# A change to a kernel

A Trainium2 kernel in raw Bass. Each change is traced through the code before it is run; then its result is given, and at the end why.

## The inputs

From the reference program:

~~~python
D_MODEL = 1024
BATCH = 1
SEQ = 256
DEPTH = 2
N_META = 16
N_MIXERS = 2
N_A_LAYERS = (DEPTH + 1) // 2
N_B_LAYERS = DEPTH // 2
DA_HEADS = 8
DA_HEAD_DIM = D_MODEL // (2 * DA_HEADS)
DA_V_DIM = 2 * DA_HEAD_DIM
Q_BLOCK = 128
SUBLN_EPS = 1e-5
RW_HEAD_DIM = 64
RW_HEADS = D_MODEL // RW_HEAD_DIM
RW_DECAY_LORA = 64
RW_AAA_LORA = 64
RW_GATE_LORA = 160
RW_N_MIX = 6
RW_LNX_EPS = 64e-5
D_FF = 2816
N_EXPERTS = 8
TOP_K = 2
D_FF_EXPERT = 3584
LN_EPS = 1e-5
DEEPNORM_ALPHA = (2.0 * DEPTH) ** 0.25
DEEPNORM_BETA = (8.0 * DEPTH) ** -0.25
N_EVEN = (DEPTH + 1) // 2
N_ODD = DEPTH // 2
MLA_HEADS = 8
MLA_Q_RANK = 384
MLA_KV_RANK = 256
MLA_NOPE = 64
MLA_ROPE = 32
MLA_V = 64
MLA_QK = MLA_NOPE + MLA_ROPE
RET_HEADS = 8
RET_DK = 64
RET_DV = 64
RET_CHUNK = 128
RET_DECAY_BASE = 5.0
GLA_HEADS = 4
GLA_DK = 128
GLA_DV = 256
GLA_GATE_RANK = 16
GLA_TAU = 16.0
GLA_CHUNK = 64
CONV_W = 3
ROPE_THETA = 10000.0
EPS = 1e-6
EVEN_OUT = MLA_HEADS * MLA_V + RET_HEADS * RET_DV
def setup_inputs(seed=0):
    out = dict(first_inputs(seed))
    for name, value in second_inputs(seed + 1).items():
        if name != "x":
            out[name + "_2"] = value
    return out
def setup_inputs(seed=0):
    import zlib
    import numpy as np
    out = dict(_drawn_inputs(seed))
    spreads = {}
    factors = {'attn_lam_k2': 5.596,
     'attn_subln_g': 2.674,
     'rw_k_k': 3.286,
     'rw_lnx_g': 3.473,
     'rw_lnx_b': 3.015,
     'mla_q_norm_2': 8.0,
     'mla_kv_norm_2': 8.0,
     'mla_q_head_norm_2': 8.0,
     'mla_k_head_norm_2': 8.0,
     'ret_out_norm_2': 18.808,
     'mix_norm_odd_2': 2.926,
     'gla_b_gate_fwd_2': 3.871,
     'gla_b_gate_bwd_2': 3.927,
     'gla_out_norm_2': 19.209,
     'ffn_conv_b_2': 13.97,
     'ffn_norm_2': 8.0}
    for name, (base, spread) in spreads.items():
        noise = np.random.default_rng([zlib.crc32(name.encode()), seed]).standard_normal(out[name].shape)
        drawn = base * np.exp(spread * noise) if base else spread * noise
        out[name] = __import__('jax').numpy.asarray(drawn.astype(out[name].dtype))
    for name, factor in factors.items():
        out[name] = (out[name] * factor).astype(out[name].dtype)
    return out
~~~

## The kernel

This version passes the check below. Parts that the changes do not touch are left out, as marked.

~~~python
import numpy as np
import concourse.bass as bass
from concourse import mybir
from contextlib import ExitStack, nullcontext
D, T0, T1, C, C0 = 1024, 272, 256, 64, 16
FF, FE, NE = 2816, 3584, 8
ALPHA = float(4.0 ** 0.25)
LAM_INIT = 0.8 - 0.6 * float(np.exp(0.0))
BW = 3072
RING = 3
SLOTS = 2
PIECE = 1024
# ... lines 13 to 185 left out
def scan_consts():
    f = np.float32
    s, t = (np.arange(128) % 64)[:, None], np.arange(64)[None, :]
    c = [("gm0", 2 * C, lambda _: np.concatenate([s < t[:, 0:C], s <= t[:, 0:C]], axis=1).astype(f)),
         ("gm1", 2 * C, lambda _: np.concatenate([s > t[:, 0:C], s >= t[:, 0:C]], axis=1).astype(f)),
         ("id2", 64, lambda _: (s == t).astype(f)),
         ("rows", 8, lambda _: np.concatenate([s < n for n in (C, C0) * 4], axis=1).astype(f))]
    for lv in range(6):
        def level(a, b, lv=lv):
# ... lines 195 to 198 left out
    at0[[0, *range(C0, T0, C)]] = 0
    at1 = np.ones(T0, f)
    at1[::C] = 0
# ... lines 202 to 242 left out
class Counting:
    def step(self, *args, **kw):
        return self
    wait_ge = then_inc = matmul = transpose = tensor_tensor = tensor_scalar = scalar_tensor_tensor = step
    tensor_copy = memset = tensor_reduce = reciprocal = copy_predicated = tensor_tensor_scan = step
    activation = dma_start = nop = step
# ... lines 249 to 274 left out
    high, low, slot, before = {}, {}, {}, {}
# ... lines 276 to 325 left out
def build(nc, x_d, ws_d, par_d, con_d, dis_d, scn_d, rel_d, ow_d, moe_d, pos_d, out_d):
# ... lines 327 to 330 left out
    with ctx:
# ... lines 332 to 364 left out
        ps_t = ctx.enter_context(nc.psum_tensor("ps", [128, 8, 512], fp32))
# ... lines 366 to 436 left out
        class Parts:
            def __init__(self, name, s, n, T, step, off=0):
                self.name, self.step, self.T, self.off = name, step, T, off
                self.hf, self.lf = xh[s], xl[s]
                self.h, self.l = (v[s][:, off:off + n * T].rearrange("p (n t) -> p n t", n=n) for v in (xh, xl))
            def ready(self, k):
                return dv["low", self.name, k - k % self.step]
# ... lines 444 to 457 left out
        def warm_pe(w, e, key, n):
            b, free = psum.take(("warm", key))
            w.wait_ge(*free, IN_CON)
            def fill(n):
                for _ in range(n):
                    e.matmul(PS[:, b, 0:256], con("o1024"), con_t[:, WARM:WARM + 256], start=True, stop=True)
            fill(n)
            return fill
        def linear_tile_pe(w, e, name, n, i, x, T, *begin, rows=128, fill=None, each=0):
# ... lines 467 to 470 left out
            for k in range(nk):
                if n == 0:
                    if fill and k and k % x.step == 0:
                        fill(each)
# ... lines 475 to 479 left out
        def linear_pe(w, e, name, x, T, *begin, rows=128, fill=None, each=0):
            for n, i in enumerate(tiles[name]):
                linear_tile_pe(w, e, name, n, i, x, T, *begin, rows=rows, fill=fill, each=each)
# ... lines 483 to 507 left out
        def residual_pe(w, e, name, x, T, key, src, fill=None, each=0):
# ... lines 509 to 511 left out
            for n, i in enumerate(tiles[name]):
# ... lines 513 to 517 left out
                linear_tile_pe(w, e, name, n, i, x, T, fill=fill, each=each)
# ... lines 519 to 521 left out
            warm_pe(w, e, (key, "centring"), 2)
# ... lines 523 to 529 left out
        def layer_norm_dve(w, e, key, src, dst, small, T, x, then=None):
# ... lines 531 to 596 left out
        def staged(n, stages):
            for step in range(n + stages - 1):
                for j in range(stages - 1, -1, -1):
                    if 0 <= step - j < n:
                        yield j, step - j
        WARM = cc["o128"][0]
        X = cut(xt, 0, 8, T0)
# ... lines 604 to 632 left out
        def attention_pe(w, e):
# ... lines 634 to 685 left out
            warm_pe(w, e, "sub scale", 6)
# ... lines 687 to 855 left out
        def ffn_pe(w, e):
            linear_pe(w, e, "ffn_gu", x_ffn, T0, fill=warm_pe(w, e, "ln00", 11), each=3)
# ... lines 858 to 908 left out
        WHOLE = [(c0, C) for c0 in range(C0, T0, C)]
# ... lines 910 to 933 left out
        def project_pe(w, e):
            fill = warm_pe(w, e, "ln01", 15)
            for m in range(2):
                linear_pe(w, e, f"rkv{m}", x_mix[m], T0, fill=None if m else fill, each=2)
# ... lines 938 to 995 left out
        def project_dve(w, e):
# ... lines 997 to 1003 left out
            def step(m, k):
# ... lines 1005 to 1009 left out
            for m in range(2):
                for n, i in enumerate(tiles[f"rkv{m}"]):
                    split_low(w, e, i)
                    step(m + 1, n)
                step(m + 1, 8)
# ... lines 1015 to 1074 left out
        class Direction:
            def __init__(self, n, t, o):
# ... lines 1077 to 1084 left out
                self.G = tile(16, 2 * C)
# ... lines 1086 to 1095 left out
                self.x_side, self.y_side = (1, 0) if n == 0 else (0, 1)
        dirs = [Direction(0, ring_flat, BW + 256), Direction(1, arena, tail_o)]
        HEADS = [(i + 4 * x, p) for i in range(4) for x in range(2) for p in range(2)]
        STRAIGHT = [(i, p) for i in range(8) for p in range(2)]
        SAME = [(i, p) for i, p in HEADS if i // 4 != p]
        OTHER = [(i, p) for i, p in HEADS if i // 4 == p]
        TILES = [i + 4 * x for i in range(4) for x in range(2)]
        def own(p, n=64):
            return slice(64 * p, 64 * p + n)
        def part(j, i, n=64):
            return own(j ^ (i // 4), n)
        def g_slot(i, p):
            return 8 * (i // 2 % 2) + 4 * p + 2 * (i // 4) + i % 2
        def y_slot(i, p):
            return 4 * p + i % 4
        def bank(b, i):
            return b + i // 4
        def col(i, n=64):
            return slice(64 * (i % 4), 64 * (i % 4) + n)
        def side(v, lv, s):
            m = 2 ** lv
            if len(v.shape) == 2:
                return v.rearrange("q (b s m) -> q b s m", s=2, m=m)[:, :, s, :]
            return v.rearrange("q i (b s m) -> q i b s m", s=2, m=m)[:, :, :, s, :]
        def halves(v, lv):
            return v.rearrange("q (i b m) -> q i b m", i=8, m=2 ** lv)
        def spread(v, lv):
            return v.rearrange("q x (i t) -> q (x i) t", i=4)[:, :, 0:32].rearrange("q i (b m) -> q i b m", m=2 ** lv)
        def level_mask(name, lv, s, n=8):
            m = side(sn(f"{name}{lv}").bitcast(u32), lv, s)
            return m[:, None, :, :].broadcast_to([128, n, 32 // 2 ** lv, 2 ** lv])
        def eights(b, n=64):
            return PS[:, b:b + 2, 0:256].rearrange("q x (i t) -> q x i t", i=4)[:, :, :, 0:n]
        def pairs(v):
            return v.rearrange("q (x i) t -> q x i t", x=2)
        def fours(v, lv):
            return v.rearrange("q x (i b m) -> q x i b m", i=4, m=2 ** lv)
        PREPARE, LEAD = 6, 6
        VV, va1, gate = KK, HW, Rr
        oc, nw = columns(out_weights())
        ow = cut(Kr.rearrange("p a t -> p (a t)"), 0, nw)
        BEFORE_GATES = 28
        def wo(name, k):
            return ow[:, oc[name][0] + 128 * k:oc[name][0] + 128 * k + 128]
        def streams(steps, bonus, late):
            runs = [steps(n) for n in range(2)]
            for _ in range(LEAD):
                next(late, None)
                next(runs[0])
            next(runs[1])
            for _ in range(PREPARE - 2):
                next(runs[1])
                next(runs[0])
            next(runs[1])
            runs.append(bonus())
            while runs:
                runs = [g for g in runs if next(g, "end") != "end"]
        def y_first(n, c0):
            return (c0 < 144) == (n == 0)
        def levels(cn):
            return 6 if cn == C else 4
        def window(d, j, i, c0):
            a = j * AB + i * T0 + c0
            return d.flat[:, a:a + 64]
        def scan_pe(w, e):
            w.wait_ge(ac["project"], IN_SCN)
            def steps(n):
                d = dirs[n]
                for hf in range(2):
                    for name, src in (("w2", HW), ("a2", HA)):
                        for i in range(4):
                            b, free = psum.take((name, n, hf, i))
                            w.wait_ge(*free)
                            c = 128 * (4 * hf + i)
                            e.matmul(PS[:, b, 0:T0], sn(name)[64 * n:64 * n + 64, c:c + 128], src[64 * n:64 * n + 64, :], start=True, stop=True).then_inc(
                                *pe.on(name, n, hf, i))
                        yield
                yield
                if n == 0:
                    warm_pe(w, e, "decays", 12)
                yield
                warm_pe(w, e, ("prepared", n), 10)
                w.wait_ge(dv["prepared", n, 1], IN_CON)
# ... lines 1179 to 1184 stand in the diff
                        for i, p in HEADS:
                            if i // 2 % 2 == q:
                                x = 128 * (g_slot(i, p) % 4)
                                for j in range(2):
                                    out = PS[part(j, i), b + p, x:x + 2 * C].rearrange("s (r t) -> s r t", r=2)
                                    if cn == C:
                                        last = e.matmul(out, window(d, j, i, c0)[own(p)], d.AR[own(p), :, i, cs], start=True, stop=True)
                                    else:
                                        last = e.matmul(out[:, 0, 0:cn], window(d, j, i, c0)[own(p)], d.AR[own(p), 0, i, cs], start=True, stop=True)
                        last.then_inc(*pe.on("G", *u, q))
                        if q == 0:
                            b, free = psum.take(("Vt", *u))
                            w.wait_ge(*free)
                            for i in TILES:
                                x = 128 * (i % 4)
                                last = e.matmul(PS[part(1, i), b, x:x + 128], Vr[:, i, c0:c0 + 64], con("ident"), start=True, stop=True)
                            last.then_inc(*pe.on("Vt", *u))
                        yield
                    b, free = psum.take(("Ut", *u), 2)
                    w.wait_ge(*free)
                    for i, p in HEADS:
                        last = e.matmul(PS[part(0, i, cn), b + p, col(i, cn)], d.AR[own(p), 0, i, cs], d.BK[own(p), 0, i, cs], start=True, stop=True)
                    last.then_inc(*pe.on("Ut", *u))
                    b, free = psum.take(("BKt", *u), 2)
                    w.wait_ge(*free)
                    for j in range(2):
                        for i in TILES:
# ... lines 1212 to 1217 stand in the diff
                        w.wait_ge(*free, dv["Y", *u, lv - 1])
                        for i, p in HEADS:
# ... lines 1220 to 1225 stand in the diff
                            b, free = psum.take(("Y", *u, lv), 2)
                            w.wait_ge(*free)
                            for i, p in HEADS:
                                last = e.matmul(spread(PS[part(0, i), b:b + 2, :], lv)[:, y_slot(i, p)], d.X[own(p, cn), i, :],
                                                side(d.T[own(p, cn), i, :], lv, d.y_side), start=True, stop=True)
                            last.then_inc(*pe.on("Y", *u, lv))
                        b, free = psum.take(("X", *u, lv), 2)
                        w.wait_ge(*free)
# ... lines 1234 to 1239 stand in the diff
                    for i, p in HEADS:
                        last = e.matmul(PS[own(p, cn), bank(b, i), col(i)], d.G[part(1, i, cn), g_slot(i, p), 0:cn], d.NV[part(1, i, cn), 2 * i + p, :], start=i % 4 == 0, stop=not ci and i % 4 == 3)
                    if ci:
                        last.then_inc(*pe.on())
                        across = pe.now()
                        w.wait_ge(dv["S", n, ci - 1])
                        for i, p in SAME + OTHER:
                            if (i, p) == OTHER[0]:
                                w.wait_ge(across)
                            last = e.matmul(PS[own(p, cn), bank(b, i), col(i)], d.AR[own(p), 0, i, cs], d.S[own(p), i, :], start=False, stop=i % 4 == 3)
                    last.then_inc(*pe.on("Z", *u))
                    yield
                    b, free = psum.take(("N", *u), 2)
                    w.wait_ge(*free, ac["Z", *u], dv["X", *u, levels(cn) - 1])
                    for i, p in HEADS:
                        last = e.matmul(PS[part(0, i), b + p, col(i)], d.X[own(p, cn), i, :], d.Z[own(p, cn), i, :], start=True, stop=True)
                    last.then_inc(*pe.on("N", *u))
                    yield
                    if ci < d.last:
                        b, free = psum.take(("S", *u), 2)
                        w.wait_ge(*free)
                    if cn == C:
                        by, free = psum.take(("y", *u), 2)
                        w.wait_ge(*free)
                    if ci:
                        for i, p in STRAIGHT:
                            last = e.matmul(PS[own(p), bank(by, i), col(i, cn)], d.S[own(p), i, :], d.AR[own(p), 1, i, cs], start=i % 4 == 0, stop=False)
                        last.then_inc(*pe.on())
                        straight = pe.now()
                    w.wait_ge(ac["N", *u])
                    if ci < d.last:
                        w.wait_ge(ac["BKt", *u])
                        for i, p in STRAIGHT:
                            last = e.matmul(PS[own(p), bank(b, i), col(i)], d.BKt[:, i, p, :], d.NV[:, 2 * i + p, :], start=i % 4 == 0, stop=i % 4 == 3)
                        last.then_inc(*pe.on("S", *u))
                        yield
                    if cn < C:
                        continue
                    if ci:
                        w.wait_ge(straight)
                    for i, p in STRAIGHT:
                        last = e.matmul(PS[own(p), bank(by, i), col(i, cn)], d.NV[:, 2 * i + p, :], d.G[:, g_slot(i, p), C:C + cn], start=not ci and i % 4 == 0, stop=i % 4 == 3)
                    last.then_inc(*pe.on("y", *u))
                    yield
            def bonus():
                for k in range(8):
                    for n in range(2):
                        b, free = psum.take(("out a", n, k))
                        w.wait_ge(*free)
                        e.matmul(PS[:, b, 0:T0], sn("a2")[64 * n:64 * n + 64, 128 * k:128 * k + 128], HA[64 * n:64 * n + 64, :], start=True, stop=True).then_inc(
                            *pe.on("out a", n, k))
                    yield
                    if k:
                        colsum_pe(w, e, ("quad", k - 1), "blk", VV[:, k - 1:k, :], 1, T0, dv["quad", k - 1])
                    for _ in range(3):
                        yield
                yield
                colsum_pe(w, e, ("quad", 7), "blk", VV[:, 7:8, :], 1, T0, dv["quad", 7])
                for _ in range(BEFORE_GATES):
                    yield
                for k in range(8):
                    b, free = psum.take(("gate", k))
                    w.wait_ge(*free, IN_OW)
                    e.matmul(PS[:, b, 0:T0], wo("g2", k), HG, start=True, stop=False)
                    e.matmul(PS[:, b, 0:T0], wo("g2b", k)[0:32, :], HG2[0:32, :], start=False, stop=True).then_inc(*pe.on("rwkv gate", k))
                    yield
            streams(steps, bonus, late_pe(w, e))
            pe.mark("scan")
        lam_w = -float(np.exp(-0.5))
        def scan_act(w, e):
            w.wait_ge(IN_SCN, IN_PAR)
            def steps(n):
                d = dirs[n]
                for hf in range(2):
                    d0 = slice(4 * hf, 4 * hf + 4)
                    t1, t2 = d.t1[hf], d.t2[hf]
                    for name, dst, bias in (("w2", t1, f"w0{n}"), ("a2", t2, f"a0{n}")):
                        for i in range(4):
                            w.wait_ge(pe[name, n, hf, i])
                            e.activation(dst[:, i, :], PS[:, psum[name, n, hf, i], 0:T0], ACT.Sigmoid, bias=par(bias)[:, 4 * hf + i:4 * hf + i + 1]).then_inc(
# ... lines 1320 to 1341 left out
                for ci, (c0, cn) in enumerate(d.chunks):
                    u = (n, ci)
                    w.wait_ge(pe["Vt", *u])
                    real = sn("rows")[:, int(cn < C):int(cn < C) + 1]
# ... lines 1346 to 1356 left out
                    for lv in range(1, levels(cn)):
# ... lines 1358 to 1377 left out
                    if cn < C:
                        continue
                    if y_first(n, c0):
                        w.wait_ge(pe["y", *u])
                        e.activation(pairs(Yb[:, :, c0:c0 + cn]), eights(psum["y", *u], cn), ACT.Copy).then_inc(*ac.on("y", c0))
# ... lines 1383 to 1406 left out
        def scan_dve(w, e):
# ... lines 1408 to 1411 left out
            def steps(n):
                d = dirs[n]
                for hf in range(2):
# ... lines 1415 to 1428 left out
                    e.tensor_tensor(K, K, Kr[:, d0, :], MUL).then_inc(*dv.on("keys", n, hf))
                    yield
                for hf in range(2):
# ... lines 1432 to 1434 left out
                    def split(v):
                        return v[:, :, C0:T0].rearrange("q i (c t) -> q i c t", t=C)
                    w.wait_ge(ac["decay", n, hf])
                    here, past, first = (slice(1, T0), slice(0, T0 - 1), 0) if n == 0 else (slice(0, T0 - 1), slice(1, T0), C - 1)
                    if n == 0:
                        e.tensor_copy(d.PC[:, d0, 0:1], R[:, :, C0 - 1:C0]).then_inc(*dv.on())
                    e.tensor_copy(d.PC[:, d0, 1:5], split(R)[:, :, :, C - 1 - first]).then_inc(*dv.on())
# ... lines 1442 to 1452 left out
                for ci, (c0, cn) in enumerate(d.chunks):
                    u = (n, ci)
                    for q in range(2):
                        b = psum["G", *u, q]
                        w.wait_ge(pe["G", *u, q])
                        z = 2 * C if cn == C else cn
# ... lines 1459 to 1464 left out
                    m = sn(f"{d.y_level}0")[:, 0:cn].bitcast(u32)
                    e.copy_predicated(pairs(d.Y[:, :, 0:cn]), m[:, None, None, :].broadcast_to([128, 2, 4, cn]), eights(b, cn)).then_inc(*dv.on("Y", *u, 0))
                    psum.gone["Ut", *u] = [dv.now()]
                    m = sn(f"{d.x_level}0")[:, d.x_side:cn:2].bitcast(u32)[:, None, None, :].broadcast_to([128, 2, 2, cn // 2])
                    g = d.G.rearrange("s (q k) t -> s q k t", q=2)
                    for x in range(2):
                        for p in range(2):
                            k = g_slot(4 * x, p)
                            e.copy_predicated(d.X[own(p), 4 * x:4 * x + 4, d.x_side:cn:2].rearrange("s (q i) t -> s q i t", q=2), m[own(x)], g[own(x), :, k:k + 2, d.x_side:cn:2]).then_inc(*dv.on())
                    dv.mark("X", *u, 0)
                    yield
                    for lv in range(1, levels(cn)):
                        yield
                        if lv < levels(cn) - 1:
# ... lines 1479 to 1489 left out
                    if ci < d.last:
                        b = psum["S", *u]
                        c = 1 + c0 // C if cn == C else 0
# ... lines 1493 to 1498 left out
                            e.tensor_tensor(d.S, d.S, decay, MUL).then_inc(*dv.on("S", *u))
                        else:
                            e.tensor_tensor(pairs(d.S), eights(b), pairs(decay), MUL).then_inc(*dv.on("S", *u))
                            psum.gone["S", *u] = [dv.now()]
                        yield
                    if cn < C:
                        continue
                    if not y_first(n, c0):
                        b = psum["y", *u]
                        w.wait_ge(pe["y", *u], ac["y", c0])
                        y = Yb[:, :, c0:c0 + cn]
                        e.tensor_tensor(pairs(y), pairs(y), eights(b, cn), ADD).then_inc(*dv.on())
# ... lines 1511 to 1549 left out
        def out_pe(w, e):
# ... lines 1551 to 1561 left out
            warm_pe(w, e, "y scale", 7)
# ... lines 1563 to 1568 left out
            residual_pe(w, e, "rw_o", x_ro, T0, "ln10", Rr, fill=warm_pe(w, e, "rw_o", 0), each=1)
# ... lines 1570 to 1622 left out
        T = T1
# ... lines 1624 to 1637 left out
        iota, before, ones = (m_con[:, mc[n][0]:mc[n][0] + 128] for n in ("iota", "lt", "ones"))
# ... lines 1639 to 1680 left out
        def router_pe(w, e):
# ... lines 1682 to 1688 left out
            warm_pe(w, e, "router", 7)
# ... lines 1690 to 1701 left out
            warm_pe(w, e, "places", 3)
# ... lines 1703 to 1709 left out
            warm_pe(w, e, "gathered", 6)
# ... lines 1711 to 1720 left out
            warm_pe(w, e, "routed", 7)
# ... lines 1722 to 1759 left out
                e.tensor_tensor(g2[:, j], g2[:, j], con("before").rearrange("p (e j) -> p e j", e=8), MUL).then_inc(*dv.on())
# ... lines 1761 to 2067 left out
        def moe_end_pe(w, e):
            w.wait_ge(*bar("experts"))
            warm_pe(w, e, "experts", 12)
# ... lines 2071 to 2242 left out
        def even_pe(w, e):
            for n, i in enumerate(tiles["e_c"]):
# ... lines 2245 to 2247 left out
                if n == 2:
                    warm_pe(w, e, "e_c", 9)
# ... lines 2250 to 2264 left out
            for j in range(2):
                for q in range(2):
                    b, free = psum.take(("ret turned", j, q))
                    w.wait_ge(*free, po["keys and queries"])
# ... lines 2269 to 2271 left out
            for a in ("q", "k"):
                M = heads[a][0]
                warm_pe(w, e, ("heads", a), 9 if a == "q" else 11)
# ... lines 2275 to 2332 left out
            warm_pe(w, e, "ret squares", 1)
# ... lines 2334 to 2339 left out
            warm_pe(w, e, "ret scales", 5)
# ... lines 2341 to 2482 left out
        def even_dve(w, e):
# ... lines 2484 to 2616 left out
            def distances(g):
                D = Dt[g % 3]
# ... lines 2619 to 2659 left out
        def even_pool(w, e):
# ... lines 2661 to 2664 left out
            po.mark("keys and queries")
# ... lines 2666 to 2803 left out
        def odd_pe(w, e):
# ... lines 2805 to 2828 left out
            for n in range(2):
# ... lines 2830 to 2838 left out
                for j in range(2):
                    b, free = psum.take(("keys turned", n, j))
# ... lines 2841 to 2843 left out
                    last.then_inc(*pe.on("keys turned", n, j))
# ... lines 2845 to 2849 left out
            def state(i):
                w.wait_ge(*([dv["gla state", i - 1]] if i > 1 else [ac["gla state"]] if i else [*free, ac["keys turned", 1, 1]]))
# ... lines 2852 to 2888 left out
            warm_pe(w, e, "gla scales", 4)
# ... lines 2890 to 2894 left out
            warm_pe(w, e, "o_o", 4)
            linear_pe(w, e, "o_o", x_oo, T)
            pe.mark("odd")
        def odd_act(w, e):
# ... lines 2899 to 2955 left out
            for n in range(2):
                for j in range(2):
                    w.wait_ge(pe["keys turned", n, j])
                    e.activation(KDTs[n][:, j, :], PS[:, psum["keys turned", n, j], :], ACT.Copy).then_inc(*ac.on("keys turned", n, j))
                    psum.gone["keys turned", n, j] = [ac.now()]
# ... lines 2961 to 3244 left out
~~~

## The check

Each version is built for the chip and then run in the instruction-level simulator with its race detector on. The run must end, and the outputs must be finite and agree with the reference within bounds. A version can fail by a data race, a semaphore race, a deadlock, NaN or inf, wrong values, a read of memory that it has not written, or a refusal by the build. The simulator fills memory that was never written with NaN and refuses most reads of bytes that still belong to an earlier tile.

## Change 1, to the kernel above

~~~diff
--- before.py
+++ after.py
@@ -1179,6 +1179,9 @@
                 for ci, (c0, cn) in enumerate(d.chunks):
                     u = (n, ci)
                     cs = slice(c0, c0 + cn)
+                    def thin(*step):
+                        if cn < C:
+                            warm_pe(w, e, ("short chunk", *step), 3)
                     for q in range(2):
                         b, free = psum.take(("G", *u, q), 2)
                         w.wait_ge(*free)
@@ -1212,6 +1215,7 @@
                             x = 128 * (i % 4)
                             last = e.matmul(PS[part(j, i), bank(b, i), x:x + 128], window(d, j, i, c0), con("ident"), start=True, stop=True)
                     last.then_inc(*pe.on("BKt", *u))
+                    thin("keys")
                     yield
                     for lv in range(1, levels(cn)):
                         b, free = psum.take(("T", *u, lv), 2)
@@ -1220,6 +1224,7 @@
                             last = e.matmul(fours(PS[own(p, cn), b:b + 2, 0:128], lv)[:, i // 4, i % 4], d.G[part(0, i, cn), g_slot(i, p), 0:cn],
                                             side(d.Y[part(0, i, cn), y_slot(i, p), :], lv, d.y_side), start=True, stop=True)
                         last.then_inc(*pe.on("T", *u, lv))
+                        thin("T", lv)
                         yield
                         w.wait_ge(ac["T", *u, lv], dv["X", *u, lv - 1])
                         if lv < levels(cn) - 1:
@@ -1234,6 +1239,7 @@
                         for i, p in HEADS:
                             last = e.matmul(spread(PS[own(p), b:b + 2, :], lv)[:, i], d.T[own(p, cn), i, :], side(d.X[own(p, cn), i, :], lv, d.x_side), start=True, stop=True)
                         last.then_inc(*pe.on("X", *u, lv))
+                        thin("X", lv)
                         yield
                     b, free = psum.take(("Z", *u), 2)
                     w.wait_ge(*free, ac["Vt", *u])
~~~

### Trace

1. The diff, in order.
 - Hunk 1 defines `thin(*step)` inside `scan_pe`'s chunk loop. When `cn < C` it calls `warm_pe` with key `("short chunk", *step)` and count 3.
 - Hunk 2 calls `thin("keys")` after the `BKt` increment, before the yield.
 - Hunk 3 calls `thin("T", lv)` after the `T` increment.
 - Hunk 4 calls `thin("X", lv)` after the `X` increment.
 - Each call takes one PSUM bank, waits on `*free, IN_CON`, and issues three 256-column matmuls. No `then_inc` is added, and no SBUF is allocated.

2. Does the closure see the right `cn`? `thin` is redefined on every trip and called only in that trip. `cn` is a local of one `steps(n)` generator, so the other direction cannot rebind it. `w` and `e` come from `scan_pe`. Every call follows the definition, so all names resolve.

3. How many calls take effect? `levels(16)` is 4, so `lv` runs 1, 2, 3. One short chunk gives keys, T1, X1, T2, X2, T3, X3: seven banks and 21 matmuls. A 64-column chunk gives none.

4. Can two directions use one key, since `n` is absent from it? The `Direction` lines that fill `chunks` are left out. The printed hints point to direction 0 alone: `if n == 0: e.tensor_copy(d.PC[:, d0, 0:1], ...)` fills the slot that `c = ... else 0` selects for the short chunk, while direction 1 gets only columns 1 to 4. Within direction 0 the seven keys differ from each other and from `("prepared", n)` and `"decays"`. No printed consumer looks up `psum["warm", ...]`.

5. Are the operands legal and written? `con("o1024")` and `con_t[:, WARM:WARM + 256]` are the operands of every other warm-up, and `IN_CON` is waited on inside `warm_pe`. The output is `PS[:, b, 0:256]`, which is 1024 bytes of a 2 KiB bank. Each matmul uses `start=True, stop=True`, so nothing accumulates on old data.

6. Can the fill overwrite a live tile? `start=True` clears written-bits across its bank, so an open accumulation there would be lost. The bank comes from `psum.take`, and `w.wait_ge(*free, IN_CON)` precedes the matmuls. Open groups in this loop are `Z` and `y`. In the short chunk `ci` is 0, `Z` is taken after the last `thin`, and `y` is not taken because `cn < C`. Direction 1 starts later and has six levels in its first chunk, so its first `y` comes after these fills.

7. Who orders the next user of the warm bank? No engine reads it, so that user's first access is a PE write. The Trainium skill's TensorE page states that MATMULs start and complete in program order, so the later write lands afterwards. Row tiles differ: the fill spans 128 rows and `G` or `X` use 64. The PSUM page warns about different row tiles in one bank; the full-height fill occupies every row group, so it cannot run beside a 64-row matmul. `("prepared", n)` has the same shape before `G`.

8. Are semaphore counts moved? `thin` follows each `last.then_inc(*pe.on(...))`, and `warm_pe` calls neither `pe.on` nor `pe.mark`. The values for `T`, `X` and `BKt` therefore stay. `b` and `free` inside `warm_pe` are its own locals, and the caller takes again before its next use of `b`.

9. Can shifted banks break a pair? Pairs are addressed as `b:b + 2`, so the allocator must keep b at most 6. The take of one bank for `Vt` and those in `bonus` already mix with pairs. The body of `take` is left out.

10. Can the extra takes deadlock? Running the short chunk: G0 2, Vt 1, G1 2, Ut 2, BKt 2, warm 1, T1 2, warm 1, then Y1 2, X1 2, warm 1. A fill waits for an older holder's release. Printed releases hang on the holder's own PE event: `psum.gone["Ut", *u]` follows the `Y` level-0 copy, and the `S` release follows its product. Every earlier holder in this chunk other than the fills has its PE increment issued before `thin` runs. `X` at `lv` feeds DVE, whose next need is a PE event already issued. A cycle would need DVE or ACT to wait on a later PE item of direction 1 first; the three streams yield in matching order, but part of those lines is left out.

11. Weighing. Values cannot change, since nobody reads the fills. The riskiest access is the fill after `X` at each level, where bank reuse is tightest; `w.wait_ge(*free, IN_CON)` closes the overwrite. The residue is a slot cycle through the unseen allocator, which no printed line indicates. The forecast is a pass.

Verdict before the run: it passes the check (chance of passing: 83 in 100).

### Result

The version passed the check. It also gave the right result on a Trainium2 chip.

## Why change 1 passed

A near version failed with a data race:

~~~text
PsumBankConflict: PSUM bank conflict (core 0): DVE READ(ps) and the earlier PE WRITE(ps) both use PSUM bank 7, partitions 0-31, and nothing orders them: the earlier instruction is PE instruction #3422 and engine DVE is only synchronized with PE instructions through #3403.
Prior Instruction I-3801 :  PE Matmult out=[dt.float32@ps_set+3584:[[4096, 128], [1, 256]]] in=[dt.float32@con_set+256:[[1304, 128], [1, 256]], dt.float32@con_set+128:[[1304, 128], [1, 128]]] start_tensor_calc=True stop_tensor_calc=True tile_size=(128, 128) tile_position=(0, 0) 
[cut]
~~~

From that version to this one:

~~~diff
--- before.py
+++ after.py
@@ -1177,13 +1177,10 @@
                 warm_pe(w, e, ("prepared", n), 10)
                 w.wait_ge(dv["prepared", n, 1], IN_CON)
-                fill = None
                 for ci, (c0, cn) in enumerate(d.chunks):
                     u = (n, ci)
                     cs = slice(c0, c0 + cn)
-                    if cn < C:
-                        fill = warm_pe(w, e, "short chunk", 0)
-                    def thin():
+                    def thin(*step):
                         if cn < C:
-                            fill(3)
+                            warm_pe(w, e, ("short chunk", *step), 3)
                     for q in range(2):
                         b, free = psum.take(("G", *u, q), 2)
@@ -1219,5 +1216,5 @@
                             last = e.matmul(PS[part(j, i), bank(b, i), x:x + 128], window(d, j, i, c0), con("ident"), start=True, stop=True)
                     last.then_inc(*pe.on("BKt", *u))
-                    thin()
+                    thin("keys")
                     yield
                     for lv in range(1, levels(cn)):
@@ -1228,5 +1225,5 @@
                                             side(d.Y[part(0, i, cn), y_slot(i, p), :], lv, d.y_side), start=True, stop=True)
                         last.then_inc(*pe.on("T", *u, lv))
-                        thin()
+                        thin("T", lv)
                         yield
                         w.wait_ge(ac["T", *u, lv], dv["X", *u, lv - 1])
@@ -1243,5 +1240,5 @@
                             last = e.matmul(spread(PS[own(p), b:b + 2, :], lv)[:, i], d.T[own(p, cn), i, :], side(d.X[own(p, cn), i, :], lv, d.x_side), start=True, stop=True)
                         last.then_inc(*pe.on("X", *u, lv))
-                        thin()
+                        thin("X", lv)
                         yield
                     b, free = psum.take(("Z", *u), 2)
~~~

The place most easily broken is the PSUM bank that each warm-up fill writes. In this version `thin` calls `warm_pe(w, e, ("short chunk", *step), 3)`, so every fill runs `psum.take` afresh and then `w.wait_ge(*free, IN_CON)` directly before its three matmuls. A bank whose last tile DVE still reads is waited for.

The near version took the bank once, with `fill = warm_pe(w, e, "short chunk", 0)`, and later called `fill(3)`. The inner `fill(n)` loop only issues matmuls into `PS[:, b, 0:256]` for the old `b`; it takes nothing and waits for nothing. The `G`, `Vt`, `Ut`, `BKt`, `T`, `Y` and `X` takes come between, so the allocator could hand that bank to another tile.

The message fits: the PE write has a 256-column output with `con_set` operands, both flags True and tile size (128, 128), the shape of a fill. It lies in bank 7, and DVE, synchronized with PE only through #3403, reads that bank with #3422 unordered. Which tile DVE was reading is not printed; likely one of this loop's products. That two engines on one bank and quadrant collide is in the message and on the Trainium skill's PSUM page.

The trace in hindsight. The forecast was right. Step 6 decided it: the bank comes from `psum.take` and the wait precedes the matmuls. No step that the verdict rests on is false. Two details are loose. Step 7 gives `X` 64 rows, but in the short chunk `d.T[own(p, cn), i, :]` has 16, which leaves its argument standing. Step 6 omits `S` from the groups that span several matmuls; `S` starts and stops between two yields, after the last `thin` of the short chunk.

Step 7 argued only for the next PE writer. An engine reading a later tile in the bank waits on a later PE increment, and the Trainium skill's TensorE page has matmuls complete in program order, so such a reader is covered too; the trace left this unsaid.

Step 4 (the chunk list), step 9 (pairs) and step 10 (slot cycle) rested on left-out lines. The pass shows that the run ended without a conflict or a deadlock; the chip run gave the right result.

To carry over. When filler matmuls are added between tiles that share a bank allocator, check that each burst takes its bank and waits for its release at the point of issue, because a bank kept from an earlier take may already belong to a tile that another engine reads.
